# A change to a kernel

A Trainium2 kernel in raw Bass. Each change is traced through the code before it is run; then its result is given, and at the end why.

## The inputs

From the reference program:

~~~python
D_MODEL = 1024
BATCH = 1
SEQ = 512
DEPTH = 1
D_BRANCH = 512
N_BRANCHES = 3
EPS = 1e-6
GMLP_CHUNK = 128
GMLP_GROUPS = 4
GMLP_GDIM = D_BRANCH // GMLP_GROUPS
GLA_HEADS = 4
GLA_DK = D_BRANCH // 2 // GLA_HEADS
GLA_DV = D_BRANCH // GLA_HEADS
GLA_GATE_RANK = 16
GLA_GATE_TAU = 16.0
GLA_CHUNK = 64
DSA_HEADS = 4
DSA_HDIM = D_BRANCH // DSA_HEADS
DSA_IDX_HEADS = 4
DSA_IDX_DIM = 64
DSA_QBLOCK = 128
DSA_TOPK_MAX = 256
N_BUCKETS = 32
MAX_DISTANCE = 128
N_GROUPS = 4
EXPERTS_PER_GROUP = 4
N_EXPERTS = N_GROUPS * EXPERTS_PER_GROUP
D_EXPERT = 256
TOPK_IN_GROUP = 2
IN_SIZES = (
    D_BRANCH, D_BRANCH,
    GLA_HEADS * GLA_DK, GLA_HEADS * GLA_DK,
    GLA_HEADS * GLA_DV, GLA_HEADS * GLA_DV,
    GLA_GATE_RANK,
    DSA_HEADS * DSA_HDIM, DSA_HEADS * DSA_HDIM, DSA_HEADS * DSA_HDIM,
    DSA_IDX_HEADS * DSA_IDX_DIM, DSA_IDX_DIM, DSA_IDX_HEADS,
    N_BRANCHES * D_MODEL,
)
N_IN = sum(IN_SIZES)
N_META = 16
BLOCK_Q = 128
META_PAD = BLOCK_Q - N_META
def setup_inputs(seed=0):
    out = dict(first_inputs(seed))
    for name, value in second_inputs(seed + 1).items():
        if name != "x":
            out[name + "_2"] = value
    return out
def setup_inputs(seed=0):
    import zlib
    import numpy as np
    out = dict(_drawn_inputs(seed))
    spreads = {}
    factors = {'gmlp_ln_g': 4.503,
     'gmlp_ln_b': 22.964,
     'gmlp_b_s': 2.959,
     'gla_b_gate': 6.052,
     'gla_norm_g': 3.163,
     'dsa_qnorm_g': 8.0,
     'dsa_knorm_g': 8.0,
     'b_branch_gate': 4.775,
     'b_group': 51.369,
     'b_router': 44.499,
     'b_forget_2': 4.888,
     'g_ffn2_post_2': 3.684,
     'rel_bias': 4.629}
    for name, (base, spread) in spreads.items():
        noise = np.random.default_rng([zlib.crc32(name.encode()), seed]).standard_normal(out[name].shape)
        drawn = base * np.exp(spread * noise) if base else spread * noise
        out[name] = __import__('jax').numpy.asarray(drawn.astype(out[name].dtype))
    for name, factor in factors.items():
        out[name] = (out[name] * factor).astype(out[name].dtype)
    return out
~~~

## The kernel

This version passes the check below. Parts that the changes do not touch are left out, as marked.

~~~python
from contextlib import ExitStack
import numpy as np
import concourse.bass as bass
from concourse import mybir
F32 = mybir.dt.float32
F32R = mybir.dt.float32r
ALU = mybir.AluOpType
ACT = mybir.ActivationFunctionType
AX = mybir.AxisListType.X
P = 128
D = 1024
SQ_OWN = 3
KT = D // P
SEQ = 512
META = 16
TALL = SEQ + META
NTOK = SEQ // P
DB = 512
BT = DB // P
EPS = 1e-6
RING = 3
CH = 2048
# ... lines 23 to 33 left out
CHUNK = 64
SUB = 16
# ... lines 36 to 50 left out
CONV_ROW = 48
# ... lines 52 to 57 left out
class PsumWalk:
# ... lines 59 to 61 left out
        self.more = 0
    def claim(self):
        if self.g >= SLOTS:
            self.eng.wait_ge(self.free[self.g % SLOTS], self.g // SLOTS + self.more)
        return self.g % SLOTS
    def made(self, ins):
        ins.then_inc(self.ready[self.g % SLOTS], 1)
        self.g += 1
    def arrive(self):
        self.eng.wait_ge(self.ready[self.g % SLOTS], self.g // SLOTS + 1 + self.more)
        return self.g % SLOTS
    def release(self, ins):
        ins.then_inc(self.free[self.g % SLOTS], 1)
        self.g += 1
    def skip(self, n=1):
        self.g += n
    def wait_released(self, g):
        self.eng.wait_ge(self.free[g % SLOTS], g // SLOTS + 1 + self.more)
    def wait_made(self, g):
        self.eng.wait_ge(self.ready[g % SLOTS], g // SLOTS + 1 + self.more)
class Link:
    def __init__(self, eng, sem):
        self.eng, self.sem, self.n, self.more = eng, sem, 0, 0
    def mark(self, ins):
        self.n += 1
        ins.then_inc(self.sem, 1)
        return self.n
    def wait(self, n=None):
        self.eng.wait_ge(self.sem, (self.n if n is None else n) + self.more)
    def __call__(self, ins):
        self.mark(ins)
        self.wait()
def token_groups(T):
    return (P, T // P) if T <= 512 else (T // 6, 6)
def halves(T):
    return [(0, T)] if T <= 512 else [(0, T // 2), (T // 2, T // 2)]
def build(nc, a, one_hot, out):
    with ExitStack() as ctx:
        BASE = 1280
        names = {}
        def at(name, off, shape, dt=F32):
            names[name] = off
            return nc.alloc_sbuf_tensor_at(name, [P] + list(shape), dt, offset=off)
        def sem(name):
# ... lines 106 to 114 stand in the diff
        HH_AT = B
        HH = at("HH", B, [KT, TALL], F32R); B += KT * TALL * 4
        HL_AT = B
        HL = at("HL", B, [KT, TALL], F32R); B += KT * TALL * 4
        ident = at("ident", B, [P]); B += 512
        ones = at("ones", B, [P]); B += 512
        tri = at("tri", B, [P]); B += 512
        outside = at("outside", B, [P]); B += 512
        C1 = at("C1", B, [P]); B += 512
# ... lines 124 to 129 stand in the diff
        c_act = at("c_act", B, [KT]); B += 32
        iw = at("iw", B, [NTOK, 4]); B += 64
        b_fox = at("b_fox", B, [8]); B += 32
        relb = at("relb", B, [4]); B += 32
        eps = at("eps", B, [8]); B += 32
        gain1 = at("gain1", B, [KT]); B += 32
        gain2 = at("gain2", B, [KT]); B += 32
        tri2 = at("tri2", B, [CHUNK]); B += 256
        nmax = at("nmax", B, [32]); B += 128
        den = at("den", B, [32]); B += 128
        rden = at("rden", B, [32]); B += 128
        stats = at("stats", B, [NTOK, 6]); B += 96
        mv = at("mv", B, [NTOK, 2]); B += 32
        rstd = at("rstd", B, [NTOK]); B += 32
        ebl = at("ebl", B, [2, 8]); B += 64
        b_route = at("b_route", B, [32]); B += 128
        rsc = at("rsc", B, [32]); B += 128
        A0 = B
        room = nc.sbuf_usable_end - A0
        def ar(name, off, shape, dt=F32):
            assert off + int(np.prod(shape)) * 4 <= room, (name, off, room)
            return at(name, A0 + off, shape, dt)
        def hf(name, off, shape, dt=F32):
            assert off + int(np.prod(shape)) * 4 <= 3 * KT * TALL * 4
            return at(name, HF_OFF + off, shape, dt)
# ... lines 155 to 219 left out
        XSH = hf("XSH", 0, [NTOK, KT, P], F32R)
        XSL = hf("XSL", 16384, [NTOK, KT, P], F32R)
# ... lines 222 to 226 left out
        YSH = hf("YSH", KT * TALL * 4, [NTOK, D], F32R)
        YSL = [ar(f"YSL{j}", off, [D], F32R) for j, off in enumerate((36864, 65536, 73216, 49152))]
# ... lines 229 to 231 left out
        rt = ar("rt", 69952, [16, NTOK, 4])
        rp = ar("rp", 70976, [NTOK, 16])
        cmb = ar("cmb", 71232, [NTOK, 16])
        wtab = ar("wtab", 71488, [NTOK * 16])
        rq = ar("rq", 71744, [8, 24])
# ... lines 237 to 261 stand in the diff
        free = [sem(f"psum_free{s}") for s in range(SLOTS)]
        w_in_sem = [sem(f"chunk_landed{s}") for s in range(RING)]
        hi_done = sem("chunk_hi_done")
        split = sem("chunk_split")
        begun = sem("chunk_begun")
# ... lines 267 to 295 left out
        r_ready = sem("residual_tile_ready")
        lg_ready = sem("logits_ready")
        p_ready = sem("probs_ready")
        pn_ready = sem("probs_normed")
        gla_dve = sem("gla_factors_ready")
# ... lines 301 to 306 stand in the diff
        yl_ready = sem("y_lo_ready")
        merged_ready = sem("merged_ready")
        moe_act = sem("swiglu_act_ready")
        area_free = sem("projection_tiles_taken")
        h2_ready = sem("h2_tile_ready")
# ... lines 312 to 344 left out
        MOD_TILE = 13
        MOD_PE = (1, 3, 5)
        MODS_AT = [2] + [1] * 14 + [0] * 2
        SMALL_TILE = 24
        n_p1, n_m1, n_wo = len(P1), 18, 4
# ... lines 350 to 356 stand in the diff
        def mod_dve(n):
            return n - sum(m < n for m in MOD_PE)
        def mod_slot(n):
            if n < MOD1:
                x = (n + 2) % 4
                return (mod_more[:, x - 2] if x >= 2 else mod_raw[:, x]), mod_in[x], 16 * (n // 4 + 1)
            return mod_raw[:, n % 2], mod_in[n % 2], 16 * (n // 2 - 1)
        @block.sync
        def _(sp):
            count = [0, 0]
# ... lines 367 to 373 stand in the diff
            def cols(name, c0):
                load(wk(name)[:, :, c0:c0 + 256], KT, 256)
            def load_mod(n):
                if 4 <= n < MOD1 and n - 4 not in MOD_PE:
# ... lines 378 to 385 left out
            def row(name, r, n, tile, src=None):
                s = src if src is not None else a[name].rearrange("a (r n) -> (a r) n", n=P)
# ... lines 388 to 405 left out
            sp.dma_start(meta_sb[0:META, :], a["meta_tokens_2"]).then_inc(oh_in, 16)
# ... lines 407 to 414 left out
            sp.dma_start(b_route[:, 0:4], a["b_group"][0:1, :].to_broadcast([P, 4])).then_inc(small_in, 16)
            sp.dma_start(b_route[:, 4:20], a["b_router"][0:1, :].to_broadcast([P, 16])).then_inc(small_in, 16)
# ... lines 417 to 437 left out
            sp.dma_start(ln_rows[:, 0, :], a["gmlp_ln_g"][0:1, :].to_broadcast([P, DB])).then_inc(gm_in, 16)
            sp.dma_start(ln_rows[:, 1, :], a["gmlp_ln_b"][0:1, :].to_broadcast([P, DB])).then_inc(gm_in, 16)
            sp.dma_start(bs_rows[:, :, :], a["gmlp_b_s"].rearrange("a g t -> a (g t)").to_broadcast([P, 4 * P])
                         .rearrange("p (g t) -> p g t", g=4)).then_inc(gm_in, 16)
            def merge_loads(w_gate, gate0, w_up, n_br):
                for mq in range(2):
                    c0 = count[0]
# ... lines 445 to 455 left out
            def swiglu_loads(gate, up, down, units):
                load(gate(0), KT, 256)
                load(up(0), KT, 256)
                c0 = count[0]
# ... lines 460 to 521 left out
        def _(pool):
            pool.memset(ident[:, :], 0.0).then_inc(consts, 1)
            pool.memset(ones[:, :], 1.0).then_inc(consts, 1)
            pool.memset(outside[:, :], 0.0).then_inc(consts, 1)
# ... lines 526 to 534 left out
            def split_chunk(c, s, more=0):
                pool.wait_ge(hi_done, c + 1 + more * RING)
                pool.tensor_tensor(w_lo[:, s, :], w_raw[:, s, :], w_hi[:, s, :].bitcast(F32), ALU.subtract).then_inc(split, 1)
# ... lines 538 to 556 left out
        def _(pe):
            W = PsumWalk(pe, ready, free)
            mm = nc.tensor.matmul
            cur = {"c": 0, "more": 0}
            def begin_chunk():
                c = cur["c"]
                pe.wait_ge(split, c + 1 + cur["more"])
# ... lines 564 to 566 left out
            def product(o, l, r, **k):
                ins = mm(o, l, r, **k)
                if cur["fresh"]:
                    ins.then_inc(begun, 1)
# ... lines 571 to 579 left out
            def fm_chunk(nk, mt, rh, rl_, T):
# ... lines 581 to 583 left out
                for m in range(mt):
                    s = W.claim()
                    for k in range(nk):
                        cs = slice(P * m, P * m + P)
# ... lines 588 to 607 left out
            def spread_rms(c0, T):
                G, J = token_groups(T)
                s = W.claim()
                for j in range(J):
                    bank, col = (0, G * j) if T <= 512 else (j // 3, G * (j % 3))
# ... lines 613 to 615 left out
            def sum_squares(T, sq, last=KT - 1):
                G, J = token_groups(T)
# ... lines 618 to 748 left out
            def attention(combos, logits, keys, pr, pT, values, o):
                N = len(combos)
                for n in range(N + 3):
                    if n < N:
                        s = W.claim()
                        W.made(logits(s, *combos[n]))
                    if 0 <= n - 2 < N:
                        i, h = combos[n - 2]
                        att["n"] += 1
                        pe.wait_ge(pn_ready, att["n"])
                        s = W.claim()
                        for c0, kt, kn in keys(i):
                            bank, col = (0, P * kt) if kt < 4 else (1, 0)
                            ins = nc.tensor.transpose(PS[0:kn, s, bank, col:col + P], pr[:, (n - 2) % 3, c0:c0 + kn], ident[:, :])
                        att[n - 2] = W.g
                        W.made(ins)
                    if 0 <= n - 3 < N:
                        i, h = combos[n - 3]
                        W.wait_released(att[n - 3])
                        s = W.claim()
                        ks = keys(i)
                        for x, (c0, kt, kn) in enumerate(ks):
                            ins = mm(o(s, h), values(kt, kn, h), pT[0:kn, (n - 3) % 2, kt, :], start=x == 0, stop=x == len(ks) - 1)
                        W.made(ins)
# ... lines 773 to 784 left out
            for j in range(2):
                pe.wait_ge(gla_dve, j + 1)
                for hh in range(2):
                    s = W.claim()
                    hp = slice(64 * hh, 64 * hh + 64)
# ... lines 790 to 811 left out
            for h in range(4):
                s = W.claim()
                j, hp = h // 2, slice(64 * (h % 2), 64 * (h % 2) + 64)
# ... lines 815 to 826 left out
            def merge(n_br, yh, yl, t0_):
                rh_, rl_ = h_operands(t0_, SEQ)
                for mq in range(2):
                    c0, g0 = cur["c"], W.g
# ... lines 831 to 971 left out
            def swiglu(units, T, t0_):
# ... lines 973 to 977 left out
                def down(n, par, more=0):
                    pe.wait_ge(moe_act, base + n + 1 + more)
                    fm_chunk(2, KT, lambda k: ah[:, par, k, 0:T], lambda k: al[:, par, k, 0:T], T)
                up()
                c0, g0 = cur["c"], W.g
# ... lines 983 to 1002 left out
            tok5 = [(META + P * t, P) for t in range(NTOK)] + [(0, META)]
            full, real = h_operands(0, TALL), h_operands(META, SEQ)
            for n_p, (kind, c0) in enumerate(P2):
                if n_p == FORGET_AT:
                    s = W.claim()
                    for k in range(KT):
# ... lines 1009 to 1044 stand in the diff
            norm(SEQ)
            await_h(now=False)
            swiglu(FF_UNITS, SEQ, 0)
            norm(SEQ)
            pe.wait_ge(r_done, 1)
            for t in range(NTOK):
                for half in range(2):
                    s = W.claim()
                    for k in range(4):
                        ins = nc.tensor.transpose(PS[:, s, 0, P * k:P * k + P],
                                                  R[:, 4 * half + k, META + P * t:META + P * t + P], ident[:, :])
                    W.made(ins)
            assert cur["c"] == NCHUNK
        @block.scalar
        def _(act):
# ... lines 1060 to 1063 left out
            def ps(s, T=SEQ):
                return PS[:, s, 0, 0:T] if T <= 512 else PS[:, s, 0:2, 0:T // 2]
            def sv(ap, T):
                return ap if T <= 512 else ap.rearrange("p (b n) -> p b n", b=2)
            def evac(out_, func=ACT.Copy, src=None, **k):
                s = W.arrive()
                W.release(af(out_, ps(s) if src is None else src(s), func, **k))
            def root(T):
                G, J = token_groups(T)
                s = W.arrive()
                W.release(af(rsc[0:G, 0:J], PS[0:G, s, 0, 0:J], ACT.Sqrt, scale=1.0 / D, bias=eps[0:G, 0:1]))
            def norm(T, src, shift=None, split=True, tiles=True):
                for k in range(KT):
# ... lines 1077 to 1081 left out
                    af(Hf[:, k, 0:T], src(k), ACT.Square).then_inc(sq_ready, 1)
# ... lines 1083 to 1086 left out
            def shift_and_split(T, shift=None):
                for k in range(KT):
# ... lines 1089 to 1095 left out
                    af(HH[:, k, 0:T], Hf[:, k, 0:T], ACT.Copy).then_inc(hh_ready, 1)
            hi = {"c": 0, "rounds": 0}
            def next_hi():
# ... lines 1099 to 1102 left out
                act.wait_ge(w_in_sem[c % RING], 16 * (c // RING + 1) + rounds * 16)
                if c >= RING:
                    act.wait_ge(begun, c - 1 + rounds * RING)
                af(w_hi[:, c % RING, :], w_raw[:, c % RING, :], ACT.Copy).then_inc(hi_done, 1)
# ... lines 1107 to 1143 left out
            for n, (_, c0) in enumerate(P1):
                if n == n_p1 - 1:
                    evac(wsT[:, :, :], src=lambda s: PS[:, s, 0, :].rearrange("p (g t) -> p g t", g=4))
                    act.wait_ge(var_ready, 1)
                    af(rstd[:, :], mv[:, :, 1], ACT.Sqrt, bias=eps[:, 0:1]).then_inc(std_ready, 1)
# ... lines 1149 to 1165 left out
            def attention(combos, width, lg, pr, scale, pT, keys, dst, o):
                N = len(combos)
                for n in range(N + 3):
                    if n < N:
                        i, h = combos[n]
                        W.skip(1)
                        n_["lg"] += 1
                        act.wait_ge(lg_ready, n_["lg"])
                        w, c = width(i), n % 32
                        af(pr[:, n % 3, 0:w], lg[:, n % 2, 0:w], ACT.Exp, bias=nmax[:, c:c + 1], scale=scale,
                           accum_out=den[:, c:c + 1]).then_inc(p_ready, 1)
                    if 0 <= n - 2 < N:
                        i, h = combos[n - 2]
                        s = W.arrive()
                        par = (n - 2) % 2
                        if keys:
                            L.mark(af(pT[0:META, par, 4, :], PS[0:META, s, 1, 0:P], ACT.Copy))
                        W.release(af(pT[:, par, 0:i + 1, :], PS[:, s, 0, 0:(i + 1) * P].rearrange("p (k t) -> p k t", t=P), ACT.Copy))
                    if 0 <= n - 3 < N:
                        i, h = combos[n - 3]
                        s = W.arrive()
                        W.release(af(dst(i, h), o(s, h), ACT.Copy))
# ... lines 1188 to 1202 left out
            L.wait()
            for j in range(2):
                L.mark(af((t0, t1)[j][:, :], (t0, t1)[j][:, :], ACT.Exp, scale=-1.0))
            L.wait()
            for j in range(2):
                af((t0, t1)[j][:, :], (t0, t1)[j][:, :], ACT.Ln, bias=eps[:, 1:2]).then_inc(gla_act, 1)
            seq = 0
            for j in range(2):
                for _ in range(7):
# ... lines 1212 to 1219 left out
                    af(bb, bb, ACT.Exp, scale=1.0 / 16).then_inc(gla_act, 1)
# ... lines 1221 to 1224 left out
            af(ebl[:, :, :], ebl[:, :, :], ACT.Exp, scale=1.0 / 16).then_inc(gla_act, 1)
            W.skip(7)
            for h in range(4):
                evac(og[:, h, :].rearrange("p (c b t) -> p b c t", b=2, t=CHUNK),
                     src=lambda s: PS[:, s, :, 0:SEQ // 2].rearrange("p b (c t) -> p b c t", t=CHUNK))
            head_norms(4)
            def merge(srcs, yh, sg_, n_br, bias):
                n_["ysrc"] += 1
                act.wait_ge(y_src, n_["ysrc"])
                for n, y in enumerate(srcs):
                    af(yh[:, n, :], y, ACT.Copy).then_inc(yh_ready, 1)
                for mq in range(2):
# ... lines 1237 to 1248 left out
                    c0 = hi["c"]
# ... lines 1250 to 1261 left out
            def merged_split():
                n_["merged"] += 1
                act.wait_ge(merged_ready, n_["merged"])
                for k in range(KT):
                    af(HH[:, k, 0:SEQ], Hf[:, k, 0:SEQ], ACT.Copy).then_inc(hh_ready, 1)
# ... lines 1267 to 1280 left out
            for k in range(KT):
# ... lines 1282 to 1286 left out
                af(Hf[:, k, 0:SEQ], Hf[:, k, 0:SEQ], ACT.Identity, bias=modc[:, 24 + k:25 + k]).then_inc(h2_ready, 1)
            def expert_hi(c):
                x = c % M_SLOTS
                act.wait_ge(m_landed[x], 32 * (c // M_SLOTS + 1))
                af(m_hi[x][:, :], m_raw[x][:, :], ACT.Copy).then_inc(m_hi_done, 1)
            evac(rrow[0:20, :], src=lambda s: PS[0:20, s, 0, :])
            for t in range(NTOK):
# ... lines 1294 to 1297 left out
                af(TMH[:, t, :, :].rearrange("p k (m a) -> p m a k", a=16),
                   PS[:, s, :, :].rearrange("p b (m a k) -> p (b m) a k", a=16, k=KT), ACT.Copy).then_inc(tmh_ready, 1)
# ... lines 1300 to 1302 left out
            for k in range(KT):
# ... lines 1304 to 1309 left out
                if k == 1:
                    act.wait_ge(ex_ready, 1)
                    L(af(rt[:, 0, :, :], rt[:, 0, :, :], ACT.Exp))
                    af(rt[:, 15, :, 0:1], rt[:, 15, :, 0:1], ACT.Exp).then_inc(ex_done, 1)
            act.wait_ge(sched_ready, 1)
            def block_hi(blk):
                j = act.value_load(sched[0:1, 0, blk:blk + 1], min_val=0, max_val=NTOK - 1)
                af(XBH[:, blk % 2, :, :].rearrange("p k n -> p (k n)"),
                   XSH[:, bass.ds(j, 1), :, :].rearrange("p j k n -> p (j k n)"), ACT.Copy).then_inc(xb_hi, 1)
# ... lines 1319 to 1325 left out
            def act_rows(u):
# ... lines 1327 to 1329 left out
                af(m_aT[:, :, :].rearrange("p k n -> p (k n)"), PS[:, 1, u % 2, 0:256], ACT.Copy).then_inc(at_ready, 1)
# ... lines 1331 to 1334 left out
            for n in range(UNITS):
# ... lines 1336 to 1344 left out
                if n % N_GRP == 0 and n // N_GRP >= N_GRP:
                    sorted_y = n // N_GRP - N_GRP
                    act.wait_ge(y_added, sorted_y + N_GRP)
                    af(YSH[:, sorted_y, :], ysort[:, sorted_y, :], ACT.Copy).then_inc(ysh_ready, 1)
            act.wait_ge(y_added, BLOCKS)
            af(YSH[:, NTOK - 1, :], ysort[:, NTOK - 1, :], ACT.Copy).then_inc(ysh_ready, 1)
# ... lines 1351 to 1353 left out
            def swiglu(units, T, last=False):
# ... lines 1355 to 1365 left out
                g0, c0 = W.g, hi["c"]
# ... lines 1367 to 1385 left out
            norm(TALL, lambda k: yacc[:, k, 0:TALL], split=False)
            norm(TALL, every, tiles=False)
            for m in range(4):
# ... lines 1389 to 1391 left out
                W.release(af(sv(pc[:, m, :], TALL), ps(s, TALL), ACT.Copy))
            s = W.arrive()
            W.release(af(fz[0:8, 0, :].rearrange("p (b n) -> p b n", b=2), PS[0:8, s, 0:2, 0:TALL // 2], ACT.Identity,
                         bias=b_fox[0:8, 0:1]))
            W.wait_released(W.g - 1)
            L(af(fz[0:8, 1, :], fz[0:8, 0, :], ACT.Abs))
            L(af(fz[0:8, 1, :], fz[0:8, 1, :], ACT.Exp, scale=-1.0))
            af(fz[0:8, 1, :], fz[0:8, 1, :], ACT.Ln, bias=eps[0:8, 1:2]).then_inc(gla_act, 1)
# ... lines 1400 to 1408 stand in the diff
            for m in range(4):
# ... lines 1410 to 1429 stand in the diff
            for _ in range(4):
                next_hi()
            W.skip(8)
            norm(SEQ, y_real, split=False)
            norm(SEQ, real, tiles=False)
            swiglu(FF_UNITS, SEQ, last=True)
            norm(SEQ, y_real, split=False)
            for t in range(NTOK):
                for half in range(2):
                    s = W.arrive()
                    ins = af(o_tok[:, t, 512 * half:512 * half + 512], ps(s), ACT.Copy)
# ... lines 1441 to 1444 left out
        def _(dve):
# ... lines 1446 to 1448 left out
            tt, ts, stt = v_.tensor_tensor, v_.tensor_scalar, v_.scalar_tensor_tensor
            n_ = {"r": 0, "hh": 0, "mod": 0, "hn": 0, "sq": 0, "p": 0, "y": 0}
            def ps(s, T=SEQ):
                return PS[:, s, 0, 0:T] if T <= 512 else PS[:, s, 0:2, 0:T // 2]
            def sv(ap, T):
                return ap if T <= 512 else ap.rearrange("p (b n) -> p b n", b=2)
            def h_lo(T):
                for k in range(KT):
                    n_["hh"] += 1
                    dve.wait_ge(hh_ready, n_["hh"])
                    tt(HL[:, k, 0:T], Hf[:, k, 0:T], HH[:, k, 0:T].bitcast(F32), ALU.subtract).then_inc(hl_ready, 1)
# ... lines 1460 to 1469 left out
            def norm(T, src, gain, post=None, split=True):
                G, J = token_groups(T)
# ... lines 1472 to 1474 left out
                v_.reciprocal(rsc[0:G, 0:J], rsc[0:G, 0:J]).then_inc(rs_ready, 1)
                apply_rms(T, src, gain, post, split)
            def apply_rms(T, src, gain, post=None, split=True):
# ... lines 1478 to 1486 left out
                if post is not None:
                    L.wait()
                    W.wait_released(W.g - 1)
                    for k in range(KT):
                        n_["r"] += 1
                        tt(post(k), post(k), Hf[:, k, 0:T], ALU.add).then_inc(r_ready, 1)
# ... lines 1493 to 1495 left out
            def mod_products():
# ... lines 1497 to 1507 left out
                stt(o, raw[:, KT - 1, :], c_act[:, KT - 1:KT], o, ALU.mult, ALU.add).then_inc(macc_ready, 1)
# ... lines 1509 to 1553 left out
            v_.reciprocal(rsc[:, 0:NTOK], rsc[:, 0:NTOK]).then_inc(rs_ready, 1)
# ... lines 1555 to 1560 left out
            for n, (kind, _) in enumerate(P1):
# ... lines 1562 to 1564 left out
                if n == n_p1 - 1:
# ... lines 1566 to 1570 left out
                    L.wait()
# ... lines 1572 to 1576 left out
                    tt(wsT[:, :, :], wsT[:, :, :], tri[:, :].unsqueeze(1).to_broadcast([P, 4, P]), ALU.mult).then_inc(wsT_ready, 1)
# ... lines 1578 to 1582 left out
                    L.wait()
                    for t in range(NTOK):
                        L.mark(tt(v[:, t, :], v[:, t, :], ln_rows[:, 0, :], ALU.mult))
                    L.wait()
# ... lines 1587 to 1592 left out
                if n == 0:
                    for x in range(12):
# ... lines 1595 to 1598 left out
                        src = relu_s[:, x % 2, 0:w]
# ... lines 1600 to 1626 left out
            L.wait()
            dve.sem_inc(gmlp_done, 1)
            def head_norms(items):
                for x, (src, gain, before, after) in enumerate(items):
                    if before:
                        before()
                    tt(sqh[:, x, :], src, src, ALU.mult).then_inc(hsq_ready, 1)
# ... lines 1634 to 1636 left out
                v_.reciprocal(rsc[:, 0:c], rsc[:, 0:c]).then_inc(rs_ready, 1)
# ... lines 1638 to 1643 left out
            kn = V1["dsa_knorm_g"]
            head_norms([(dq[:, h, :], eps[:, 2:3], None, None) for h in range(4)] +
                       [(dk[:, h, :], C1[:, kn:kn + 1], None, None) for h in range(4)])
            def attention(combos, logits, pr, scale, width):
                N = len(combos)
                for n in range(N + 3):
                    if n < N:
                        i, h = combos[n]
                        c = n % 32
                        logits(n % 2, i, h, nmax[:, c:c + 1])
                        ts(nmax[:, c:c + 1], nmax[:, c:c + 1], -scale, None, ALU.mult).then_inc(lg_ready, 1)
                    if 0 <= n - 1 < N:
                        i, h = combos[n - 1]
                        c = (n - 1) % 32
                        n_["p"] += 1
                        dve.wait_ge(p_ready, n_["p"])
                        L(v_.reciprocal(rden[:, c:c + 1], den[:, c:c + 1]))
                        p = pr[:, (n - 1) % 3, 0:width(i)]
                        ts(p, p, rden[:, c:c + 1], None, ALU.mult).then_inc(pn_ready, 1)
                    if 0 <= n - 2 < N:
                        W.skip(1)
                    if 0 <= n - 3 < N:
                        W.skip(1)
# ... lines 1667 to 1695 left out
            for j in range(2):
                Bj = Bc[:, j, :]
                for x in range(8):
# ... lines 1699 to 1716 left out
                    if x >= 1:
# ... lines 1718 to 1724 left out
                        elif y == 2:
                            for q in range(4):
                                cs = slice(SUB * q, SUB * q + SUB)
                                L.mark(tt(chunks(Kp[:, q, :])[:, :, cs], chunks(gk[:, j, :])[:, :, cs], chunks(b)[:, :, cs], ALU.mult))
                        else:
                            q = y - 3
                            cs = slice(SUB * q, CHUNK)
# ... lines 1732 to 1836 left out
            tot, incl, off = rq[:, 1, 0:4], rq[:, 2, 0:4], rq[:, 3, 0:4]
# ... lines 1838 to 1847 left out
            for t in range(NTOK):
                ts(perm[:, t, :], iota[:, :], rt[:, 6, t, 0:1], None, ALU.is_equal).then_inc(perm_ready, 1)
# ... lines 1850 to 1875 left out
            def expert_lo(n):
# ... lines 1877 to 1879 left out
                tt(m_lo[x][:, :], m_raw[x][:, :], m_hi[x][:, :].bitcast(F32), ALU.subtract).then_inc(m_lo_dve, 1)
# ... lines 1881 to 1915 left out
            L.wait()
# ... lines 1917 to 1929 left out
            def add_block(blk):
                dve.wait_ge(m_used, chunk_c(N_GRP * blk + N_GRP - 1) + 1)
                y = ysort[:, bass.ds(blocks[blk], 1), :].rearrange("p j n -> p (j n)")
                tt(y, y, PS[:, 2 + blk % 2, :, :].rearrange("p b n -> p (b n)"), ALU.add).then_inc(y_added, 1)
            def sorted_lo(j):
                dve.wait_ge(ysh_ready, j + 1)
                tt(YSL[j][:, :], ysort[:, j, :], YSH[:, j, :].bitcast(F32), ALU.subtract).then_inc(ysl_ready, 1)
# ... lines 1937 to 1962 left out
            def swiglu(units, T):
                for k in range(KT):
                    L.mark(v_.memset(yacc[:, k, 0:T], 0.0))
                L.wait()
# ... lines 1967 to 2005 left out
            L.mark(ts(gain1[:, :], C2[:, 8:16], 0.5, None, ALU.mult))
            L.mark(ts(gain2[:, :], C2[:, 40:48], 0.5, None, ALU.mult))
            L.wait()
            every = lambda k: R[:, k, 0:TALL]
            real = lambda k: R[:, k, META:TALL]
            norm(TALL, every, c2(0))
            swiglu(FF_UNITS, TALL)
            norm(TALL, lambda k: yacc[:, k, 0:TALL], lambda k: gain1[:, k:k + 1], post=every)
# ... lines 2014 to 2024 stand in the diff
                W.wait_released(W.g - 5)
                W.release(tt(sv(pc[:, m, :], TALL), ps(s, TALL), sv(pc[:, m, :], TALL), ALU.mult))
                W.wait_released(W.g - 1)
                for j in range(3):
                    src, w = pc[:, m, META - 2 + j:META - 2 + j + SEQ], C2[:, CONV_ROW + 4 * j + m:CONV_ROW + 4 * j + m + 1]
                    if j == 0:
# ... lines 2031 to 2057 stand in the diff
                s = W.arrive()
                W.release(v_.tensor_copy(yacc[:, m, 0:SEQ], ps(s)))
            for b in range(1, 5):
                W.wait_released(W.g - b)
            norm(SEQ, lambda k: yacc[:, k, 0:SEQ], c2(3), post=real)
# ... lines 2063 to 2090 left out
~~~

## The check

Each version is built for the chip and then run in the instruction-level simulator with its race detector on. The run must end, and the outputs must be finite and agree with the reference within bounds. A version can fail by a data race, a semaphore race, a deadlock, NaN or inf, wrong values, a read of memory that it has not written, or a refusal by the build. The simulator fills memory that was never written with NaN and refuses most reads of bytes that still belong to an earlier tile.

## Change 1, to the kernel above

~~~diff
--- before.py
+++ after.py
@@ -106,9 +106,9 @@
             return ctx.enter_context(nc.semaphore(name))
         PS = ctx.enter_context(nc.psum_tensor("PS", [P, SLOTS, 2, 512], F32))
         B = BASE
-        w_raw = at("w_raw", B, [RING, CH]); B += RING * CH * 4
+        w_raw = at("w_raw", B, [RING, CH])
+        w_lo = at("w_lo", B, [RING, CH], F32R); B += RING * CH * 4
         w_hi = at("w_hi", B, [RING, CH], F32R); B += RING * CH * 4
-        w_lo = at("w_lo", B, [RING, CH], F32R); B += RING * CH * 4
         R = at("R", B, [KT, TALL]); B += KT * TALL * 4
         HF_OFF = B
         Hf = at("Hf", B, [KT, TALL]); B += KT * TALL * 4
@@ -124,6 +124,10 @@
         C2 = at("C2", B, [P]); B += 512
         modc = at("modc", B, [48]); B += 192
         w_route = at("w_route", B, [KT, 20]); B += 640
+        identR = at("identR", B, [P], F32R); B += 512
+        outR = at("outR", B, [P], F32R); B += 512
+        selF = at("selF", B, [8], F32R)
+        selF_zero = at("selF_zero", B, [8]); B += 32
         w_forget = at("w_forget", B, [KT, 8]); B += 256
         w_gate2 = at("w_gate2", B, [256]); B += 1024
         rs = at("rs", B, [TALL]); B += TALL * 4
@@ -237,25 +241,32 @@
         sched = ar("sched", 72512, [3, 8], mybir.dt.int32)
         triS = ar("triS", 72704, [P])
         m_raw, m_lo, m_hi = [], [], []
-        for x, off in enumerate([BASE + 16384 * q for q in range(4)] + [A0 + 49152, A0 + 16384]):
+        for x, off in enumerate([BASE + 16384 * q for q in range(3)] + [A0 + 81920, A0 + 49152, A0 + 16384]):
             m_raw.append(at(f"m_raw{x}", off, [CH]))
             m_lo.append(at(f"m_lo{x}", off, [CH], F32R))
             m_hi.append(at(f"m_hi{x}", off + 8192, [CH], F32R))
-        q2 = ar("q2", 0, [4, SEQ])
-        k2 = ar("k2", 8192, [4, TALL])
-        v2 = ar("v2", 16640, [5, DB])
-        pc = ar("pc", 26880, [4, TALL])
-        yc2 = ar("yc2", 35328, [4, SEQ])
-        negF = ar("negF", 43520, [TALL])
-        fz = ar("fz", 45632, [2, TALL])
-        ya2 = ar("ya2", 49856, [4, SEQ])
-        lg2 = ar("lg2", 58048, [2, TALL])
-        pr2 = ar("pr2", 62272, [3, TALL])
-        pT2 = ar("pT2", 68608, [2, 5, P])
-        YH2 = ar("YH2", 0, [8, SEQ], F32R)
-        YL2 = ar("YL2", 16384, [8, SEQ], F32R)
-        sg2 = ar("sg2", 58048, [4, SEQ])
-        mt2 = ar("mt2", 66240, [2, SEQ])
+        yc2 = ar("yc2", 0, [4, SEQ])
+        ya2 = ar("ya2", 8192, [4, SEQ])
+        kh = ar("kh", 16384, [4, TALL], F32R)
+        kl = ar("kl", 24832, [4, TALL], F32R)
+        qh = ar("qh", 33280, [4, SEQ], F32R)
+        ql = ar("ql", 41472, [4, SEQ], F32R)
+        vh = ar("vh", 49664, [5, DB], F32R)
+        vl = ar("vl", 59904, [5, DB], F32R)
+        PTh = [ar("PT0h", 70144, [2, 2, 256], F32R), ar("PT1h", 78336, [2, 4, 256], F32R)]
+        PTl = [ar("PT0l", 74240, [2, 2, 256], F32R), ar("PT1l", 86528, [2, 4, 256], F32R)]
+        PMl = ar("PMl", 94720, [2, 2, 256], F32R)
+        pr2 = hf("pr2", 0, [3, 2, TALL])
+        PMh = hf("PMh", 12672, [2, 2, 256], F32R)
+        FS = ar("FS", 98816, [TALL], F32R)
+        FS_zero = ar("FS_zero", 98816, [TALL])
+        negF = ar("negF", 78336, [TALL])
+        fz = ar("fz", 80448, [2, TALL])
+        pc = ar("pc", 86528, [4, TALL])
+        YH2 = ar("YH2", 16384, [8, SEQ], F32R)
+        YL2 = ar("YL2", 32768, [8, SEQ], F32R)
+        sg2 = ar("sg2", 49664, [4, SEQ])
+        mt2 = ar("mt2", 57856, [2, SEQ])
         o_tok = ar("o_tok", 0, [NTOK, D])
         dist_dram = nc.dram_tensor("dist_dram", (4, 640), F32, kind="Internal").ap()
         ready = [sem(f"psum_ready{s}") for s in range(SLOTS)]
@@ -301,6 +312,10 @@
         gla_act = sem("exp_done")
         exp_arg = sem("exp_argument_ready")
         negF_ready = sem("forget_sums_ready")
+        kqv_hi = sem("kqv_hi_ready")
+        max_ready = sem("fox_row_max_ready")
+        pn2_ready = sem("fox_probs_normed")
+        pth_ready = sem("fox_probs_transposed_hi")
         inner_done = sem("gla_inner_done")
         y_src = sem("y_ready")
         yh_ready = sem("y_hi_ready")
@@ -350,7 +365,8 @@
         n_ff, n_p2, n_m2 = 3 * FF_UNITS, 12, 12
         P2 = [("fm", CC2), ("fm", CC2 + 256), ("fm", CI2), ("fm", CI2 + 256), ("fm", CB2), ("fm", CB2 + 256),
               ("fm", K2), ("fm", K2 + 256), ("fm", Q2), ("fm", Q2 + 256), ("tm", V2), ("tm", V2 + 256)]
-        FORGET_AT, SPREAD_AT = 2, 4
+        FORGET_AT = 2
+        FOX = [(m, i) for m in range(4) for i in range(NTOK)]
         NCHUNK = n_p1 + n_m1 + n_wo + n_ff + n_p2 + n_m2 + n_wo + n_ff
         BEFORE_MOE = n_p1 + n_m1 + n_wo
         block = ctx.enter_context(nc.Block())
@@ -367,7 +383,7 @@
             def load(src, shape_k, n, more=0):
                 c = count[0]
                 if c >= RING:
-                    sp.wait_ge(split, c - RING + 1 + more)
+                    sp.wait_ge(begun, c - RING + 2 + more)
                 dst = w_raw[:, c % RING, :].rearrange("p (k n) -> p k n", k=shape_k)
                 sp.dma_start(dst, src).then_inc(w_in_sem[c % RING], 16)
                 count[0] += 1
@@ -1009,36 +1025,88 @@
                         for b, (x0, n) in enumerate(halves(TALL)):
                             ins = mm(PS[0:8, s, b, 0:n], w_forget[:, k, :], Hf[:, k, x0:x0 + n], start=k == 0, stop=k == KT - 1)
                     W.made(ins)
-                if n_p == SPREAD_AT:
-                    pe.wait_ge(negF_ready, 1)
-                    for h in range(8):
-                        s = W.claim()
-                        for b, (x0, n) in enumerate(halves(TALL)):
-                            ins = mm(PS[:, s, b, 0:n], ident[0:8, h:h + 1].to_broadcast([8, P]), negF[0:8, x0:x0 + n],
-                                     start=True, stop=True)
-                        W.made(ins)
                 if kind == "tm":
                     tm_chunk(tok5)
                 elif c0 in (CB2, CB2 + 256, Q2, Q2 + 256):
                     fm_chunk(KT, 2, *real, SEQ)
                 else:
                     fm_chunk(KT, 2, *full, TALL)
-            def fox_logits(s, i, h):
-                b = 64 * (h % 2)
+            def fox_logits(m, i):
                 n_all = META + P * (i + 1)
-                for bank, c0, n in ((0, 0, min(512, n_all)), (1, 512, n_all - 512)):
-                    if n > 0:
-                        ins = mm(PS[:, s, bank, 0:n], q2[b:b + 64, h // 2, P * i:P * i + P], k2[b:b + 64, h // 2, c0:c0 + n],
-                                 start=True, stop=True)
-                return ins
-            combos2 = [(i, h) for i in range(NTOK) for h in range(8)]
+                rows = slice(P * i, P * i + P)
+                if i < NTOK - 1:
+                    s = W.claim()
+                    outs = [PS[:, s, 0, :], PS[:, s, 1, :]]
+                else:
+                    outs = []
+                    for e in range(2):
+                        outs.append(PS[:, W.claim(), :, :].rearrange("p b n -> p (b n)"))
+                        W.g += 1
+                    W.g -= 2
+                cols = [slice(0, min(512, n_all))] + ([slice(512, n_all)] if n_all > 512 else [])
+                for n, (q_, k_) in enumerate(((qh, kh), (qh, kl), (ql, kh), (None, None))):
+                    for cs in cols:
+                        for e in range(2):
+                            hp = slice(64 * e, 64 * e + 64)
+                            if n < 3:
+                                mm(outs[e][:, cs], q_[hp, m, rows], k_[hp, m, cs], start=n == 0, stop=False, skip_group_check=True)
+                            else:
+                                h = 2 * m + e
+                                mm(outs[e][:, cs], selF[hp, h:h + 1].to_broadcast([64, P]), FS[hp, cs], start=False, stop=False,
+                                   skip_group_check=True)
+                d0 = META + P * i
+                last = []
+                for e in range(2):
+                    for cs in cols:
+                        c0 = max(cs.start, d0)
+                        ins = mm(outs[e][:, c0:cs.stop], identR[:, :], outR[:, c0 - d0:cs.stop - d0], start=False, stop=True,
+                                 skip_group_check=True)
+                    if i == NTOK - 1:
+                        W.made(ins)
+                if i < NTOK - 1:
+                    W.made(ins)
+            def fox_transposes(x):
+                m, i = FOX[x]
+                pe.wait_ge(pn2_ready, x + 1)
+                for part in range(1 if i < NTOK - 1 else 2):
+                    s = W.claim()
+                    for e in range(2) if i < NTOK - 1 else (part,):
+                        src = pr2[:, x % 3, e, :]
+                        for j in range(i + 1):
+                            b = e if i < NTOK - 1 else 0
+                            nc.tensor.transpose(PS[:, s, b, P * j:P * j + P], src[:, META + P * j:META + P * j + P], ident[:, :])
+                        b, c0 = (e, P * (i + 1)) if i < NTOK - 1 else (1, 0)
+                        ins = nc.tensor.transpose(PS[0:META, s, b, c0:c0 + P], src[:, 0:META], ident[:, :])
+                    W.made(ins)
+                tgroup[x] = W.g - 1
+            def fox_values(x):
+                m, i = FOX[x]
+                hf_ = i // 2
+                W.wait_released(tgroup[x])
+                s = W.claim()
+                for e in range(2):
+                    vs = slice(64 * (2 * m + e), 64 * (2 * m + e) + 64)
+                    o = PS[0:64, s, e, :]
+                    for j in [4] + list(range(2 * hf_ + 2)):
+                        q0 = P if j == 2 * hf_ + 1 else 0
+                        if j == 4:
+                            ph_, pl_, kp = PMh[0:META, hf_, e, :], PMl[0:META, hf_, e, :], slice(0, META)
+                        else:
+                            ph_, pl_, kp = PTh[hf_][:, e, j, q0:256], PTl[hf_][:, e, j, q0:256], slice(0, P)
+                        for n, (l, r) in enumerate(((vh, ph_), (vl, ph_), (vh, pl_))):
+                            ins = mm(o[:, q0:256], l[kp, j, vs], r, start=j == 4 and n == 0, stop=j == 2 * hf_ + 1 and n == 2,
+                                     skip_group_check=True)
+                W.made(ins)
+            tgroup = {}
             W.wait_released(W.g - 1)
-            W.wait_released(W.g - 2)
-            W.wait_released(W.g - 3)
-            W.wait_released(W.g - 4)
-            attention(combos2, fox_logits, lambda i: [(0, 4, META)] + [(META + P * j, j, P) for j in range(i + 1)],
-                      pr2, pT2, lambda kt, kn, h: v2[0:kn, kt, 64 * h:64 * h + 64],
-                      lambda s, h: PS[64 * (h % 2):64 * (h % 2) + 64, s, 0, 0:P])
+            pe.wait_ge(negF_ready, 1)
+            for n in range(len(FOX) + 4):
+                if n < len(FOX):
+                    fox_logits(*FOX[n])
+                if 0 <= n - 2 < len(FOX):
+                    fox_transposes(n - 2)
+                if 0 <= n - 4 < len(FOX) and FOX[n - 4][1] % 2 == 1:
+                    fox_values(n - 4)
             merge(2, YH2, YL2, META)
             out_projection()
             norm(SEQ)
@@ -1400,9 +1468,6 @@
             for _ in range(2):
                 next_hi()
                 W.skip(2)
-            for h in range(8):
-                s = W.arrive()
-                W.release(af(sv(Hf[:, h, :], TALL), ps(s, TALL), ACT.Copy))
             for _ in range(2):
                 next_hi()
                 W.skip(2)
@@ -1410,20 +1475,59 @@
                 if m % 2 == 0:
                     next_hi()
                 s = W.arrive()
-                W.release(af(sv(k2[:, m, :], TALL), ps(s, TALL), ACT.Copy))
+                W.skip(1)
+                af(sv(kh[:, m, :], TALL), ps(s, TALL), ACT.Copy).then_inc(kqv_hi, 1)
             for m in range(4):
                 if m % 2 == 0:
                     next_hi()
-                evac(q2[:, m, :])
+                s = W.arrive()
+                W.skip(1)
+                af(qh[:, m, :], ps(s), ACT.Copy).then_inc(kqv_hi, 1)
             for c0 in (0, 256):
                 next_hi()
                 for t in range(5):
                     n = P if t < 4 else META
-                    evac(v2[0:n, t, c0:c0 + 256], src=lambda s: PS[0:n, s, 0, 0:256])
-            combos2 = [(i, h) for i in range(NTOK) for h in range(8)]
-            attention(combos2, lambda i: META + P * (i + 1), lg2, pr2, 0.125, pT2, True,
-                      lambda i, h: ya2[64 * (h % 2):64 * (h % 2) + 64, h // 2, P * i:P * i + P],
-                      lambda s, h: PS[64 * (h % 2):64 * (h % 2) + 64, s, 0, 0:P])
+                    s = W.arrive()
+                    W.skip(1)
+                    af(vh[0:n, t, c0:c0 + 256], PS[0:n, s, 0, 0:256], ACT.Copy).then_inc(kqv_hi, 1)
+            def fox_exp(x):
+                m, i = FOX[x]
+                n_all = META + P * (i + 1)
+                act.wait_ge(max_ready, x + 1)
+                for e in range(2):
+                    if e == 0 or i == NTOK - 1:
+                        s = W.arrive()
+                    src = PS[:, s, e, 0:n_all] if i < NTOK - 1 else PS[:, s, :, :].rearrange("p b n -> p (b n)")[:, 0:n_all]
+                    c = 2 * x + e
+                    ins = af(pr2[:, x % 3, e, 0:n_all], src, ACT.Exp, bias=nmax[:, c:c + 1], scale=0.125, accum_out=den[:, c:c + 1])
+                    if e == 1 or i == NTOK - 1:
+                        W.release(ins)
+            def fox_hi(x):
+                m, i = FOX[x]
+                hf_, q = i // 2, slice(P * (i % 2), P * (i % 2) + P)
+                for part in range(1 if i < NTOK - 1 else 2):
+                    s = W.arrive()
+                    W.skip(1)
+                    if i < NTOK - 1:
+                        af(PTh[hf_][:, :, 0:i + 1, q], PS[:, s, :, 0:P * (i + 1)].rearrange("p e (j q) -> p e j q", q=P), ACT.Copy)
+                        ins = af(PMh[0:META, hf_, :, q], PS[0:META, s, :, P * (i + 1):P * (i + 2)], ACT.Copy)
+                    else:
+                        af(PTh[hf_][:, part, :, q], PS[:, s, 0, :].rearrange("p (j q) -> p j q", q=P), ACT.Copy)
+                        ins = af(PMh[0:META, hf_, part, q], PS[0:META, s, 1, 0:P], ACT.Copy)
+                    ins.then_inc(pth_ready, 1)
+            def fox_out(x):
+                m, i = FOX[x]
+                q = slice(256 * (i // 2), 256 * (i // 2) + 256)
+                s = W.arrive()
+                af(ya2[0:64, m, q], PS[0:64, s, 0, 0:256], ACT.Copy)
+                W.release(af(ya2[64:128, m, q], PS[0:64, s, 1, 0:256], ACT.Copy))
+            for n in range(len(FOX) + 4):
+                if n < len(FOX):
+                    fox_exp(n)
+                if 0 <= n - 2 < len(FOX):
+                    fox_hi(n - 2)
+                if 0 <= n - 4 < len(FOX) and FOX[n - 4][1] % 2 == 1:
+                    fox_out(n - 4)
             n_["yl"] += 8
             merge([ya2[:, k, :] for k in range(4)] + [yc2[:, k, :] for k in range(4)], YH2, sg2, 2, None)
             merged_split()
@@ -2014,11 +2118,22 @@
             norm(TALL, every, c2(2))
             W.skip(4)
             W.skip(1)
+            L.mark(v_.memset(FS_zero[:, :], 0.0))
+            L.mark(v_.memset(selF_zero[:, :], 0.0))
+            L.mark(v_.tensor_copy(identR[:, :], ident[:, :]))
+            L.mark(v_.tensor_copy(outR[:, :], outside[:, :]))
+            L.wait()
+            for b in range(4):
+                L.mark(v_.tensor_copy(selF[32 * b:32 * b + 8, :], ident[32 * b:32 * b + 8, 32 * b:32 * b + 8]))
             dve.wait_ge(gla_act, 2 + seq + 1 + 1)
             L(stt(fz[0:8, 1, :], fz[0:8, 0, :], 0.0, fz[0:8, 1, :], ALU.min, ALU.subtract))
             L(v_.memset(fz[0:8, 0, :], 1.0))
             L(v_.tensor_tensor_scan(negF[0:8, :], fz[0:8, 0, :], fz[0:8, 1, :], 0.0, ALU.mult, ALU.subtract))
             L(ts(negF[0:8, :], negF[0:8, :], float(8), None, ALU.mult))
+            L.mark(v_.tensor_copy(FS[0:8, :], negF[0:8, :]))
+            L(v_.tensor_copy(FS[64:72, :], negF[0:8, :]))
+            L.mark(tt(FS[32:40, :], negF[0:8, :], FS[0:8, :].bitcast(F32), ALU.subtract))
+            L(tt(FS[96:104, :], negF[0:8, :], FS[0:8, :].bitcast(F32), ALU.subtract))
             dve.sem_inc(negF_ready, 1)
             for m in range(4):
                 s = W.arrive()
@@ -2031,27 +2146,85 @@
                         L(ts(yc2[:, m, :], src, w, None, ALU.mult))
                     else:
                         L(stt(yc2[:, m, :], src, w, yc2[:, m, :], ALU.mult, ALU.add))
-            f0 = W.g
-            W.skip(8)
             for m in range(4):
                 s = W.arrive()
                 W.release(tt(yc2[:, m, :], ps(s), yc2[:, m, :], ALU.mult))
-            W.skip(4 + 4 + 10)
-            def fox_logits(par, i, h, top):
-                s = W.arrive()
-                row = lg2[:, par, :]
-                d0 = META + P * i
-                n0 = min(512, d0 + P)
-                if d0 + P > n0:
-                    L.mark(tt(row[:, 512:TALL], PS[:, s, 1, 0:TALL - 512], Hf[:, h, 512:TALL], ALU.add))
-                W.release(tt(row[:, 0:n0], PS[:, s, 0, 0:n0], Hf[:, h, 0:n0], ALU.add))
-                W.wait_released(W.g - 1)
-                L(tt(row[:, d0:d0 + P], row[:, d0:d0 + P], outside[:, :], ALU.add))
-                L(v_.tensor_reduce(top, row[:, 0:d0 + P], AX, ALU.max))
-            for b in range(1, 9):
-                W.wait_released(f0 + 8 - b)
-            combos2 = [(i, h) for i in range(NTOK) for h in range(8)]
-            attention(combos2, fox_logits, pr2, 0.125, lambda i: META + P * (i + 1))
+            kqv = 0
+            for m in range(4):
+                kqv += 1
+                s = W.arrive()
+                dve.wait_ge(kqv_hi, kqv)
+                W.release(tt(sv(kl[:, m, :], TALL), ps(s, TALL), sv(kh[:, m, :].bitcast(F32), TALL), ALU.subtract))
+            for m in range(4):
+                kqv += 1
+                s = W.arrive()
+                dve.wait_ge(kqv_hi, kqv)
+                W.release(tt(ql[:, m, :], ps(s), qh[:, m, :].bitcast(F32), ALU.subtract))
+            for c0 in (0, 256):
+                for t in range(5):
+                    n = P if t < 4 else META
+                    kqv += 1
+                    s = W.arrive()
+                    dve.wait_ge(kqv_hi, kqv)
+                    W.release(tt(vl[0:n, t, c0:c0 + 256], PS[0:n, s, 0, 0:256], vh[0:n, t, c0:c0 + 256].bitcast(F32), ALU.subtract))
+            logit_groups, fox_parts = {}, {"n": 0}
+            def fox_max(x):
+                m, i = FOX[x]
+                n_all = META + P * (i + 1)
+                top = nmax[:, 2 * x:2 * x + 2]
+                if i < NTOK - 1:
+                    s = W.arrive()
+                    W.skip(1)
+                    L(v_.tensor_reduce(top.unsqueeze(2), PS[:, s, :, 0:n_all], AX, ALU.max))
+                else:
+                    for e in range(2):
+                        s = W.arrive()
+                        W.skip(1)
+                        L(v_.tensor_reduce(top[:, e:e + 1], PS[:, s, :, :].rearrange("p b n -> p (b n)")[:, 0:n_all], AX, ALU.max))
+                logit_groups[x] = W.g - 1
+                ts(top, top, -0.125, None, ALU.mult).then_inc(max_ready, 1)
+            def fox_scale(x):
+                m, i = FOX[x]
+                W.wait_released(logit_groups[x])
+                c = 2 * x
+                L(v_.reciprocal(rden[:, c:c + 2], den[:, c:c + 2]))
+                for e in range(2):
+                    p = pr2[:, x % 3, e, 0:META + P * (i + 1)]
+                    ins = ts(p, p, rden[:, c + e:c + e + 1], None, ALU.mult)
+                ins.then_inc(pn2_ready, 1)
+            def fox_lo(x, g):
+                m, i = FOX[x]
+                hf_, q = i // 2, slice(P * (i % 2), P * (i % 2) + P)
+                after = W.g
+                W.g = g
+                for part in range(1 if i < NTOK - 1 else 2):
+                    s = W.arrive()
+                    fox_parts["n"] += 1
+                    dve.wait_ge(pth_ready, fox_parts["n"])
+                    if i < NTOK - 1:
+                        tt(PTl[hf_][:, :, 0:i + 1, q], PS[:, s, :, 0:P * (i + 1)].rearrange("p e (j q) -> p e j q", q=P),
+                           PTh[hf_][:, :, 0:i + 1, q].bitcast(F32), ALU.subtract)
+                        ins = tt(PMl[0:META, hf_, :, q], PS[0:META, s, :, P * (i + 1):P * (i + 2)],
+                                 PMh[0:META, hf_, :, q].bitcast(F32), ALU.subtract)
+                    else:
+                        tt(PTl[hf_][:, part, :, q], PS[:, s, 0, :].rearrange("p (j q) -> p j q", q=P),
+                           PTh[hf_][:, part, :, q].bitcast(F32), ALU.subtract)
+                        ins = tt(PMl[0:META, hf_, part, q], PS[0:META, s, 1, 0:P], PMh[0:META, hf_, part, q].bitcast(F32), ALU.subtract)
+                    W.release(ins)
+                W.g = max(W.g, after)
+            t_at = {}
+            for n in range(len(FOX) + 4):
+                if n < len(FOX):
+                    fox_max(n)
+                if 0 <= n - 1 < len(FOX):
+                    fox_scale(n - 1)
+                if 0 <= n - 2 < len(FOX):
+                    t_at[n - 2] = W.g
+                    W.skip(1 if FOX[n - 2][1] < NTOK - 1 else 2)
+                if 0 <= n - 3 < len(FOX):
+                    fox_lo(n - 3, t_at[n - 3])
+                if 0 <= n - 4 < len(FOX) and FOX[n - 4][1] % 2 == 1:
+                    W.skip(1)
             W.wait_released(W.g - 1)
             merge([ya2[:, k, :] for k in range(4)] + [yc2[:, k, :] for k in range(4)], YH2, YL2, sg2, mt2, 2)
             for m in range(KT):
~~~

### Trace

1. Hunks in order.
- Allocation: `w_lo` shares the bytes of `w_raw`. `w_hi` follows at +24576.
- `identR`, `outR`, `selF` and `selF_zero` add 1056 bytes.
- Expert slot 3 moves to A0+81920. Second-block tiles are re-laid: `kh/kl`, `qh/ql`, `vh/vl`, `PTh/PTl`, `PMh/PMl`, `FS`, with `pr2` and `PMh` inside Hf.
- Four new semaphores. `SPREAD_AT` goes, `FOX` (16 pairs) comes.
- SP: ring load waits on `begun`, not `split`.
- PE: forget sums and mask enter PSUM by matmul; head pairs; values over 256 queries.
- ACT: hi copies, `fox_exp`, `fox_hi`, `fox_out`.
- DVE: `FS` and `selF` building, lo parts, `fox_max`, `fox_scale`, `fox_lo`.

2. Space. 1280 + 24576 + 24576 = 50432; R 16896 gives 67328; three Hf-sized tiles 50688 give 118016; five 512s give 120576; C2, modc, w_route give 121920; the new tiles give 122976; w_forget, w_gate2, rs give 126368; c_act to gain2 256, tri2 256, nmax/den/rden 384, stats/mv/rstd 160, ebl 64, b_route and rsc 256 give A0 = 127744. FS ends at 98816 + 2112 = 100928, so 228672. The Trainium skill's SBUF page gives 224 KiB = 229376 active, 704 above that. Does a scratch reserve apply? The old A0 was 151264 and `YSL` ended at 75264, so 226528 already fitted, above 208 KiB; a full reserve is not in force. `sbuf_usable_end` itself is not printed; 2144 bytes of growth stay unproved.

3. Ring aliasing. Pool writes `w_lo[s]` over `w_raw[s]` after `hi_done`, so ACT's read is over. Load c must follow PE's reads of chunk c-3. It waits `begun >= c-1`. `begun` rises on the first product of each chunk, so count c-1 means chunk c-2 has begun. The TensorE page states that matmuls finish in program order, hence chunk c-3 is read out. For c=3: begun 2, chunk 1 begun, chunk 0 finished. ACT's `act.wait_ge(begun, c - 1 + ...)` is the same bound for `w_hi`.

4. Can the later wait block SP? Load c needs only chunk c-2 begun, whose load is two earlier in the queue. A small load queued behind load c and needed by chunk c-2 would deadlock; that interleaving is largely left out. `MODS_AT` puts mod tiles at chunk positions, which suits a distance of two. No printed line shows a cycle.

5. Expert slots. Slots 0 to 2 cover BASE..+49152, exactly `w_raw` plus `w_hi`. Slot 3 covers A0+81920..98304. Old ar tiles could not pass about 78112, so no old ar tile is there. The waits that guard the first expert loads are left out; if slot 0 waited only on `split`, PE's reads of `w_lo` would now race. Not decidable from printed lines.

6. Tile overlaps. kh 16384–24832, kl to 33280, qh to 41472, ql to 49664, vh to 59904, vl to 70144, PT0h to 74240, PT0l to 78336, PT1h to 86528, PT1l to 94720, PMl to 98816. `pc` (86528–94976) overlaps PT1l and PMl, but both are written by DVE after its own `L(...)` waits on the `yc2` reads of pc. negF and fz lie under PT1h; ACT writes that only after transposes, which follow `negF_ready`. pr2 12672 + PMh 4096 = 16768, below 16896, so inside Hf. PE's forget product read Hf before any logit group, so ACT's first `fox_exp` is later.

7. FS and selF. `FS_zero` and `selF_zero` are memset, then `L.wait()`. selF rows 32b..32b+7 get identity. FS rows 0–7 and 64–71 hold hi, 32–39 and 96–103 lo. For e=0, rows h and 32+h give hi+lo; for e=1, 64+h and 96+h. Every row read is written, and `dve.sem_inc(negF_ready, 1)` comes after the last L wait. Both tt inputs start in quadrant 0.

8. Logits. i=0,1,2: 144, 272, 400 columns in bank e. i=3: 528 columns over two slots. Each bank gets one `start=True`, on its first column slice. Does row tiling share a bank? Bank e is written by row half e and then by the full-height mask matmul, which spans the same rows. Mask for i=3: d0=400, so outR[0:112] in 400:512 and outR[112:128] in 512:528. Correct. A mask fill near float limits could matter under F32R; the fill is left out.

9. Group numbering. P2: pc 4, forget 1, CI 4, CB 4, K 4, Q 4, V 10. DVE skips 4+1, takes 4, 4, 4, 4, 10; ACT takes 4, 1, skips 2+2+2+2, then 4, 4, 10. The eight spread groups are gone from all three engines. K, Q and V slots are released only by DVE after `kqv_hi` (18 increments, waits 1..18), so ACT and DVE never read one bank together.

10. Attention order per trip is L(n), T(n-2), V(n-4) on PE; ACT follows the same; DVE counts max, skip T, skip V, and `fox_lo` rewinds to `t_at` and restores `W.g`. `pth_ready` counts one per part on both sides. For i=3, `W.g -= 2` then two `W.made` restore the count.

11. Deadlock with SLOTS = 4 (eight banks, two per slot)? T(x) is released at DVE trip x+3, after max(x+3), so PE must issue L(x+3) first. Worst case x=3: T,T,V(1),L(6): four groups, and L(6) needs only L(5). x=0: T,L(3),L(3): the second claim needs L(1). x=5: V(3) needs T(4), released after max(7), already issued. V(x) waits T(x), freed after L(x+3), issued one trip before. No cycle.

12. Buffer reuse. exp(x) overwrites pr2 slot of x-3; `max_ready` x+1 follows L(x), which PE issued after T(x-3) at trip x-1. PT0 for x=4m+4 is written after T at trip 4m+6; V(4m+1) ran at trip 4m+5. PT1: V(4m+3) at 4m+7, next T(4m+6) at 4m+8. In-order PE closes both.

13. Values. hf=0: j=4,0,1, with j=1 only over 128:256; i=0 wrote j=0 in 0:128, i=1 wrote j=0,1 in 128:256. hf=1: j=3 only over 128:256, and j=2 is full. All read bytes are written, META rows included, since `kp` is 0:16. The unmasked triangle is handled because j=2hf+1 skips the first 128 queries. Transposes for i=2 fill 4×128 = 512 columns exactly.

14. Statistics. Columns 2x, 2x+1 reach 31 in 32. `fox_max` waits by L before scaling; `fox_scale` waits the last logit group's release, after both exponentials. ACT reads the bank only after `max_ready`, so no PSUM collision.

15. Operands. The `PTl` subtraction has three free dims (e, j, q) on the output; the DVE scalar-operands page names three 3-D patterns for tensor_tensor, which fits if the partition is counted apart. ACT moves PSUM partitions 0–63 to `ya2[64:128]`, quadrant-aligned.

16. After attention. YH2 and YL2 lie over kh..ql, sg2 and mt2 over vh and the start of vl; DVE's `W.wait_released(W.g - 1)` precedes its merge, where ACT's `y_src` wait orders YH2. Gate outputs on PE follow the last values.

17. Weighing: no fault on the printed lines. Open are the 704-byte margin and the unseen guard of the expert loads. The riskiest new access is the DMA into `w_raw` bytes still holding `w_lo`, closed by `sp.wait_ge(begun, c - RING + 2 + more)`. The forecast is a pass.

Verdict before the run: it passes the check (chance of passing: 73 in 100).

### Result

The version read memory that it had not written, or went out of bounds.

~~~text
RuntimeError: Attempt to read data for sbuf tensor selF_66 (id: 23) accessed memory that's potentially conflicting with
  - selF_zero_67 (line 104, 
~~~

## Trying a fix

The refused read is of `selF_66`; the bytes still belong to `selF_zero_67`, and line 104 is its allocation in `at`. `selF_zero` is memset on 128 partitions, but the four identity copies write `selF` only on rows 0-7, 32-39, 64-71 and 96-103. PE then reads `selF[hp, h:h+1]` over 64 rows, so 48 of them were never written as `selF`. Step 7 counted the memset through the other name as enough. `FS` has the same slip: four bands of eight rows are written, `FS[hp, cs]` reads 64. The change added both pairs. Each whole matmul tile needs a write through its own name. Copying the zeros in place supplies it, keeps the F32R output form, and must complete before the bands are written.

~~~diff
--- before.py
+++ after.py
@@ -2124,4 +2124,7 @@
             L.mark(v_.tensor_copy(outR[:, :], outside[:, :]))
             L.wait()
+            L.mark(v_.tensor_copy(FS[:, :], FS_zero[:, :]))
+            L.mark(v_.tensor_copy(selF[:, :], selF_zero[:, :]))
+            L.wait()
             for b in range(4):
                 L.mark(v_.tensor_copy(selF[32 * b:32 * b + 8, :], ident[32 * b:32 * b + 8, 32 * b:32 * b + 8]))
~~~

Both tiles are now written on all 128 partitions under the names that PE reads. The added wait orders the memsets before the copies, and the existing one orders the copies before the identity bands and the `FS` bands. No bytes or PSUM groups are added. The copies run in place across two names, as Pool's `w_raw` to `w_lo` subtraction does. The main risk is a second fault in the new attention path, which the refused read may have hidden. Chance of passing: 70 in 100.

The patched version passed the check.

The run confirms that writing all of `FS` and `selF` through their own names is enough, and shows no second fault; the patched version was not run on a chip. The same zeros end up in the same bytes, so the patch quiets the check and does not alter what PE reads. It keeps the whole change, at the price of two DVE copies and one wait. The `FS` copy was not tested alone. The try named the two waits the wrong way round: in the diff the existing `L.wait()` comes before the two copies and orders the memsets before them, and the added one comes after and orders the copies before the identity bands and the `FS` bands.

## Why change 1 failed

The deciding rule is the check's own: it refuses most reads of bytes that still belong to an earlier tile, whatever value they hold, and a matmul's read is one of them. Ownership follows the name of the last write, and a memset through an alias does not pass it to the other name.

Before the change the spread read `ident[0:8, h:h + 1]` and `negF[0:8, x0:x0 + n]`, eight rows each, all written under those names.

By the code a chip would not be harmed here. The zeros are in place, `L.wait()` stands before the partial copies, and `negF_ready` stands before PE's read. Only the checker objects.

The trace in hindsight. Step 7 went wrong where it wrote "Every row read is written". That holds for bytes, but the check follows the tile that owns them. Listing the 64 rows of `hp` against the rows written under each name would have shown the gap from printed lines alone. Step 17's "no fault on the printed lines" rested on step 7 and is false with it.

Step 1 listed `selF_zero` as a new buffer without noting that it shares `selF`'s offset, and step 6's overlap list left out the `FS` and `FS_zero` pair. Step 3 examined the other new alias, `w_lo` over `w_raw`. Pool's subtraction writes each chunk whole under the name `w_lo` before PE reads it, and the patched version keeps that alias.

Step 2's sum for the new layout recounts correctly (A0 = 127744, end 228672, margin 704), but its old end does not. `YSL` at offset 73216 has shape `[D]`, which is 4096 bytes, so it ended at 77312 and not 75264. By the printed lines the old layout therefore already reached 228576, and the growth they left unproved was 96 bytes, not 2144. The build accepted it.

To carry over. When a change zeroes a buffer through a second name at the same offset and then fills only some partitions through the first, list each partition that a reader takes and the name that last wrote it. This check refuses most reads of the remainder, a matmul's among them, even where the bytes are right.
